# A change to a kernel

A Trainium2 kernel in raw Bass. Each change is traced through the code before it is run; then its result is given, and at the end why.

## The inputs

From the reference program:

~~~python
D_MODEL = 1024
BATCH = 1
SEQ = 512
DEPTH = 2
SSM_WIDTH = D_MODEL // 4
MLSTM_WIDTH = D_MODEL // 4
NSA_WIDTH = D_MODEL // 2
D_MIX = SSM_WIDTH + MLSTM_WIDTH + NSA_WIDTH
SSM_GROUP = 16
SSM_GROUPS = SSM_WIDTH // SSM_GROUP
SSM_STATE = 64
DT_MIN = 1e-3
DT_MAX = 1e-1
MLSTM_HEADS = 4
MLSTM_HEAD_DIM = MLSTM_WIDTH // MLSTM_HEADS
MLSTM_CHUNK = 128
MLSTM_CONV = 4
NSA_HEAD_DIM = 64
NSA_HEADS = NSA_WIDTH // NSA_HEAD_DIM
NSA_KV_GROUPS = 2
NSA_KV_WIDTH = NSA_KV_GROUPS * NSA_HEAD_DIM
CMP_BLOCK = 32
CMP_STRIDE = 16
CMP_HIDDEN = 256
SEL_BLOCK = 64
SEL_TOPN = 8
WINDOW = 256
Q_BLOCK = 128
FORCE_SCORE = 1e4
NEG_INF = -1e30
ROPE_THETA = 500000.0
ROPE_DIMS = NSA_HEAD_DIM // 4
D_FF = 4 * D_MODEL
EPS = 1e-6
D_IN = SSM_WIDTH + 4 * MLSTM_WIDTH + 2 * MLSTM_HEADS + NSA_WIDTH + 6 * NSA_KV_WIDTH + 3 * NSA_HEADS
kernel_name = 'hybrid_s5_mlstm_nsa_sandwich'
F32 = jnp.float32
~~~

The reference program's inputs, by name, type and shape:

~~~text
x: float32 [1, 512, 1024]
positions: int32 [1, 512]
ln_mix_pre: float32 [2, 1024]
ln_mix_post: float32 [2, 1024]
ln_mlp_pre: float32 [2, 1024]
ln_mlp_post: float32 [2, 1024]
w_in: float32 [2, 1024, 2592]
w_out: float32 [2, 1024, 1024]
ssm_lambda_re: float32 [2, 16, 64]
ssm_lambda_im: float32 [2, 16, 64]
ssm_b_re: float32 [2, 16, 64, 16]
ssm_b_im: float32 [2, 16, 64, 16]
ssm_c_re: float32 [2, 16, 16, 64]
ssm_c_im: float32 [2, 16, 16, 64]
ssm_d: float32 [2, 256]
ssm_log_dt: float32 [2, 16]
ssm_w_glu: float32 [2, 256, 256]
mlstm_conv: float32 [2, 4, 512]
mlstm_b_i: float32 [2, 4]
mlstm_b_f: float32 [2, 4]
cmp_pe_k: float32 [2, 32, 64]
cmp_w1_k: float32 [2, 2048, 256]
cmp_w2_k: float32 [2, 256, 64]
cmp_pe_v: float32 [2, 32, 64]
cmp_w1_v: float32 [2, 2048, 256]
cmp_w2_v: float32 [2, 256, 64]
gn_ssm: float32 [2, 256]
gn_mlstm: float32 [2, 256]
gn_nsa: float32 [2, 512]
mlp_w1: float32 [2, 1024, 4096]
mlp_w2: float32 [2, 4096, 1024]
~~~

## The kernel

This version passes the check below. Parts that the changes do not touch are left out, as marked.

~~~python
from contextlib import ExitStack
import concourse.bass as bass
from concourse import mybir
F32 = mybir.dt.float32
F32R = mybir.dt.float32r
I32 = mybir.dt.int32
ALU = mybir.AluOpType
ACT = mybir.ActivationFunctionType
AX = mybir.AxisListType.X
P = 128
DEPTH, D, T = 2, 1024, 512
NT = T // P
KD = D // P
SSM, MLS, NSA = D // 4, D // 4, D // 2
NG, GH, NP_ = 16, 16, 64
NJ = NG * NP_ // P
L = P
MH, HD, KCONV = 4, 64, 4
NH, NGR = NSA // HD, 2
R = NH // NGR
CB, CS_, CHID = 32, 16, 256
# ... lines 22 to 26 left out
THETA, ROT = 500000.0, HD // 8
D_IN = SSM + 4 * MLS + 2 * MH + NSA + 6 * NGR * HD + 3 * NH
ZF = SSM + 2 * MLS
ZT = D_IN - ZF
# ... lines 31 to 35 left out
R_PRE, R_MLP, R_GN, R_D, R_CONV = 0, 8, 16, 24, 26
# ... lines 37 to 48 left out
NRAW, NSPLIT = 6, 4
# ... lines 50 to 65 left out
def low(dve, g, fl, fh, sq_t, s):
    dve.wait_ge(s["f_hi"], g + 1)
    dve.tensor_tensor(fl[:, g % 16], sq_t[:, g % 2], fh[:, g % 16].bitcast(F32), ALU.subtract).then_inc(s["f_lo"], 1)
def weight_units(t, layer):
    units = []
    cols = [(0, 512), (512, ZF)] + [(ZF + a, min(ZF + a + 512, D_IN)) for a in range(0, ZT, 512)]
# ... lines 72 to 74 left out
    for name in ("cmp_w1_k", "cmp_w1_v"):
        for j in range(CB // 4):
            src = t[name][layer, 2 * j * P:(2 * j + 2) * P, :].rearrange("(j p) c -> p j c", p=P)
            units.append((src, "whole", 2 * CHID))
    for half in range(2):
        for k in range(KD):
            units.append((t["w_out"][layer, k * P:(k + 1) * P, half * 512:half * 512 + 512], "split", 512))
    for part in range(2):
        for c in range(4):
            for k in range(KD):
                a = part * FF // 2 + c * 512
                units.append((t["mlp_w1"][layer, k * P:(k + 1) * P, a:a + 512], "split", 512))
        for half in range(2):
            for k in range(FF // 2 // P):
                a = part * FF // 2 + k * P
                units.append((t["mlp_w2"][layer, a:a + P, half * 512:half * 512 + 512], "split", 512))
    return units, [b - a for a, b in cols]
def build(nc, t, out):
    ctx = ExitStack()
    with ctx:
        at = [nc.sbuf_base]
        place = {}
        def over(name, shape, under, dt=F32):
            return nc.alloc_sbuf_tensor_at(name, shape, dt, offset=place[under])
        def sb(name, shape, dt=F32):
            place[name] = at[0]
            size = 4
            for n in shape[1:]:
                size *= n
            size = (size + 31) // 32 * 32
            tensor = nc.alloc_sbuf_tensor_at(name, shape, dt, offset=at[0])
            at[0] += size
            return tensor
        at[0] = (at[0] + 31) // 32 * 32
        h = sb("h", [P, NT, D])
        xh = sb("xh", [P, KD, T], F32R)
        xl = sb("xl", [P, KD, T], F32R)
        raw = sb("raw", [P, NRAW, 512])
        wh = sb("wh", [P, NSPLIT, 512], F32R)
        wl = sb("wl", [P, NSPLIT, 512], F32R)
        fbuf = sb("fbuf", [P, NT, D])
        gpost = sb("gpost", [P, 2, D])
        junk = over("junk", [P, D], "xl")
        ident = sb("ident", [P, P])
# ... lines 119 to 142 left out
        dt8 = sb("dt8", [NROW, 2])
        gateb = sb("gateb", [MH, 2])
        wglu = sb("wglu", [P, 2, SSM])
# ... lines 146 to 152 stand in the diff
        su = sb("su", [P, 2, T])
        qkr = sb("qkr", [P, 4, KCONV - 1 + T])
        ytok = over("ytok", [P, NT, MLS + NSA], "fbuf")
        work = at[0]
        vr = sb("vr", [P, NJ, T])
        vi = over("vi", [P, NJ, T], "fbuf")
# ... lines 159 to 170 left out
        tred = over("tred", [P, NJ, L + 1], "fbuf")
# ... lines 172 to 177 left out
        so = sb("so", [P, NT, MLS])
        rows = over("rows", [MH, 8, T], "xl")
# ... lines 180 to 187 left out
        qa = over("qa", [P, NT, R, NGR, HD], "xh")
        flat = over("flat", [P, 2, CB // 2, NGR, NCMP], "xl")
        qh = sb("qh", [P, R, T], F32R)
        ql = sb("ql", [P, R, T], F32R)
        ksh = over("ksh", [P, 2, NGR, T], "qkr", F32R)
        ksl = sb("ksl", [P, 2, NGR, T], F32R)
        vsw = sb("vsw", [P, 2, NT, NGR, HD + 1])
        vca = sb("vca", [P, NGR, HD + 1])
        rtmp = sb("rtmp", [P, 4, NT * NH * ROT])
        hg = sb("hg", [P, 4, NGR * NCMP])
# ... lines 198 to 200 left out
        diag = over("diag", [P, 2, 3, R, P], "xl", F32R)
        place["behind diag"] = place["xl"] + 2 * 3 * R * P * 4
        kch = over("kch", [P, NGR, P], "behind diag", F32R)
        place["behind kch"] = place["behind diag"] + NGR * P * 4
# ... lines 205 to 211 stand in the diff
        fh = sb("fh", [P, FF // 2 // P, T], F32R)
        fl = sb("fl", [P, FF // 2 // P, T], F32R)
        act_t = sb("act_t", [P, 2, T])
        sq_t = sb("sq_t", [P, 2, T])
        mlp_end = at[0]
        ps = [ctx.enter_context(nc.psum_tensor(f"ps{n}", [P, 512], F32)) for n in range(8)]
        def sems(text):
            made = {name: ctx.enter_context(nc.semaphore(name)) for name in text.split()}
            numbers = [x.num for x in made.values()]
            assert numbers == list(range(numbers[0], numbers[0] + len(numbers)))
            return made, range(numbers[0], numbers[0] + len(numbers))
# ... lines 223 to 229 stand in the diff
            s5_ypre s5_gelu s5_glu s5_sig s5_sq s5_ms s5_rt
            m_pad m_conv m_qk m_gateT m_fx m_ln m_rows m_exp m_colT m_bc m_cols m_arg m_w m_s m_p m_kT m_kw
            m_va n_va m_chunk m_state m_nu m_so m_out
            n_rope n_qa n_qT n_q n_ql n_kT n_kh n_k n_flat n_hid n_kcT n_kch n_kc n_gate
            n_score n_max n_diag n_diag_rest n_shifted n_exp n_av n_o n_y
            g_sq g_ms g_rt g_y""")
        raw_landed = [s[f"raw_landed{n}"] for n in range(NRAW)]
        def chain(engine, semaphore):
            count = [0]
            def link(instruction):
                count[0] += 1
                instruction.then_inc(semaphore, 1)
                engine.wait_ge(semaphore, count[0])
            return link
        wmaskT_f = over("wmaskT_f", [P, 3, P], "z")
        cmaskT_f = over("cmaskT_f", [P, NT, P], "su")
        with nc.Block() as block:
# ... lines 247 to 253 left out
            def _(pool):
# ... lines 255 to 258 left out
                for tile, value in ((ident, 0.0), (mask, 0.0), (wmask, 0.0), (cmask, 0.0), (cvalid, 1.0), (nident, 0.0),
# ... lines 260 to 266 left out
                keep_where(ident[:], [[-1, P]], 0, 1, 1.0, ALU.not_equal)
# ... lines 268 to 287 left out
            def _(dve):
# ... lines 289 to 291 left out
                for parity in range(2):
                    link(dve.tensor_reduce(par[:, parity:parity + 1], bones[:, GH * parity:P:2 * GH], AX, ALU.add))
# ... lines 294 to 311 left out
        with nc.Fori(0, DEPTH) as layer:
            with nc.Block() as block:
# ... lines 314 to 316 left out
                order = {n: k for kind in (splits, wholes) for k, n in enumerate(kind)}
                N_SPLIT = len(splits)
# ... lines 319 to 322 left out
                blocks = []
# ... lines 324 to 334 left out
                B_IN, B_OUT = 0, 6
                B_UP, B_DOWN = (8, 14), (12, 18)
                N_IN = 6 * KD
                tile_of = [NT - 1 - v // NGR for v in range(NT * NGR)]
                att = [(v, kind, n) for v in range(NT * NGR) for kind, n in key_tiles(tile_of[v])]
                att_end = [sum(x[0] <= v for x in att) for v in range(NT * NGR)]
                LAG = 3
# ... lines 342 to 353 left out
                def _(sp):
                    def load(tile, src, slow=False):
                        params.append(sp.dma_start(tile, src, allow_slow_non_contiguous=slow).then_inc(s["params_landed"], 16))
# ... lines 357 to 369 left out
                    ):
                        load(prow[row:row + src.shape[0], :], src)
# ... lines 372 to 381 left out
                    load(gpost[:, 0], t["ln_mix_post"][layer].partition_broadcast(P))
                    load(gpost[:, 1], t["ln_mlp_post"][layer].partition_broadcast(P))
                    assert len(params) == N_PARAMS
                    for n, (src, kind, width) in enumerate(units):
                        if n >= NRAW:
                            before = n - NRAW
                            sp.wait_ge(s["w_lo" if units[before][1] == "split" else "whole_used"], order[before] + 1)
# ... lines 389 to 391 left out
                        sp.dma_start(tile, src).then_inc(raw_landed[n % NRAW], 16)
                @block.gpsimd
                def _(pool):
                    def split_low(k):
                        pool.wait_ge(s["w_hi"], k + 1)
                        n = splits[k]
                        width = units[n][2]
                        pool.tensor_tensor(wl[:, k % NSPLIT, 0:width], unit_tile(n), wh[:, k % NSPLIT, 0:width].bitcast(F32),
                                           ALU.subtract).then_inc(s["w_lo"], 1)
                    pool.memset(qkr[:, :, 0:KCONV - 1], 0.0).then_inc(s["m_pad"], 1)
                    for k in range(N_IN):
                        split_low(k)
                    pool.wait_ge(s["s5_ypre"], 2)
                    pool.wait_ge(s["evacuated"], 6)
                    pool.memset(va[:], 1.0).then_inc(s["m_va"], 1)
                    pool.wait_ge(s["m_va"], 1)
                    for i in range(NT):
                        pool.tensor_copy(va[:, i, :, 0:HD], z[:, i, ZV:ZV + MLS].rearrange("p (h d) -> p h d", h=MH)).then_inc(
# ... lines 410 to 415 left out
                    for n, a in enumerate((ZVS, ZVW)):
                        for i in range(NT):
                            pool_link(pool.tensor_copy(vsw[:, n, i, :, 0:HD],
                                                       z[:, i, a:a + GW].rearrange("p (g d) -> p g d", g=NGR)))
                    pool_link(pool.memset(vca[:], 0.0))
                    pool_link(pool.memset(vca[0:NCMP, :, HD:HD + 1], 1.0))
                    def diagonals(v):
                        slot = v % 2
                        pool.wait_ge(s["n_max"], R * (v + 1))
                        if v >= 2:
                            pool.wait_ge(s["n_shifted"], att_end[v - 2])
# ... lines 427 to 430 left out
                    def summed(v):
                        i, g = tile_of[v], v % NGR
                        to = ytok[:, i, MLS + g * R * HD:MLS + (g + 1) * R * HD].rearrange("p (r d) -> p r d", r=R)
                        pool.wait_ge(s["n_o"], v + 1)
# ... lines 435 to 448 stand in the diff
                    def split_high(k):
                        n = splits[k]
                        width = units[n][2]
                        landed(act, n)
# ... lines 453 to 465 stand in the diff
                                hooks[k - start]()
                        for k in sorted(after):
# ... lines 468 to 480 stand in the diff
                            act.activation(xh[:, k], ps[k][:], ACT.Identity, scale=pcol[:, gains + k:gains + k + 1]).then_inc(
                                s["x_hi"], 1)
                    def take_in(b):
                        product_done(act, b)
# ... lines 485 to 491 left out
                        elif b == 1:
# ... lines 493 to 498 left out
                        last.then_inc(s["evacuated"], 1)
                    def take_half(b):
                        product_done(act, b)
                        for i in range(NT):
                            last = act.activation(fbuf[:, i, 512 * (b % 2):512 * (b % 2) + 512], ps[4 * (b % 2) + i][:], ACT.Copy)
                        last.then_inc(s["evacuated"], 1)
# ... lines 505 to 510 left out
                        act.activation(small[:, S_COS], small[:, S_ABS], ACT.Sin, bias=consts[:, 0:1], scale=-1.0).then_inc(
                            s["s5_trig"], 1)
                    def s5_tables():
# ... lines 514 to 520 stand in the diff
                    for n in range(2):
                        act.wait_ge(s["s5_ypre"], n + 1)
                        act.activation(tmp[:, 2 + n], tmp[:, n], ACT.Gelu_apprx_tanh).then_inc(s["s5_gelu"], 1)
# ... lines 524 to 532 left out
                    act.activation(so[:], z[:, :, ZO:ZO + MLS], ACT.Sigmoid).then_inc(s["m_so"], 1)
# ... lines 534 to 543 left out
                    for i in range(NT):
                        act.activation(qa[:, i].rearrange("p r g d -> p g r d"),
                                       z[:, i, ZQ:ZQ + NSA].rearrange("p (g r d) -> p g r d", g=NGR, r=R),
                                       ACT.Copy).then_inc(s["n_qa"], 1)
                    for r in range(R):
                        act.wait_ge(s["n_qT"], r + 1)
                        act.activation(qh[:, r], ps[r][:], ACT.Copy).then_inc(s["n_q"], 1)
                    for n in range(2):
                        act.wait_ge(s["n_kT"], n + 1)
                        act.wait_ge(s["n_va"], 4)
                        for g in range(NGR):
                            rows_ = slice(g * HD, (g + 1) * HD)
                            last = act.activation(ksh[rows_, n, g], ps[4 + n][rows_, :], ACT.Copy)
                        last.then_inc(s["n_kh"], 1)
                    for n in range(4):
                        act.wait_ge(s["whole_used"], len(wholes) // 2 * (n // 2 + 1))
                        act.activation(hg[:, n], ps[n][:, 0:NGR * NCMP], ACT.Gelu_apprx_tanh).then_inc(s["n_hid"], 1)
                    act.wait_ge(s["n_kcT"], 1)
                    act.wait_ge(s["n_va"], N_VA)
                    for g in range(NGR):
# ... lines 564 to 579 stand in the diff
                        act.activation(xh[:, k], su[:, k], ACT.Copy).then_inc(s["x_hi"], 1)
                    for k in range(2, KD):
# ... lines 582 to 593 stand in the diff
                            for n in range(4):
                                f = 4 * (b - B_UP[part]) + n
                                g = 16 * part + f
                                if g >= 2:
                                    act.wait_ge(s["f_sq"], g - 1)
                                act.activation(act_t[:, g % 2], ps[4 * (b % 2) + n][:], ACT.Relu).then_inc(s["f_relu"], 1)
                                if g >= 1 and f >= 1:
                                    high(g - 1)
                            if b == B_UP[part] + 3:
                                high(16 * part + 15)
                        return take
                    def high(g):
                        act.wait_ge(s["f_sq"], g + 1)
# ... lines 607 to 626 stand in the diff
                    def pre_norm(n):
                        root_mean(n)
                        for i in range(NT):
                            dve.tensor_scalar(fbuf[:, i], h[:, i], stat[:, 1, i:i + 1], None, ALU.mult).then_inc(s["normed"], 1)
                    def turned_low(first, gains):
                        for k in range(KD):
                            dve.wait_ge(s["x_hi"], first + k + 1)
                            dve.scalar_tensor_tensor(xl[:, k], ps[k][:], pcol[:, gains + k:gains + k + 1], xh[:, k].bitcast(F32),
                                                     ALU.mult, ALU.subtract).then_inc(s["x_lo"], 1)
# ... lines 636 to 644 stand in the diff
                    dve.tensor_copy(prow[R_DT:R_DT + NJ, :].rearrange("j (g p) -> j g p", g=2),
                                    dt8[R_DT:R_DT + NJ, :].unsqueeze(2).to_broadcast([NJ, 2, NP_])).then_inc(s["cols_turned"], 1)
                    pre_norm(0)
# ... lines 648 to 657 left out
                    link(dve.tensor_scalar(sm_(S_RHI), sm_(S_R), ROUND13, None, ALU.add))
# ... lines 659 to 665 left out
                    link(tt(tred[:], tred[:], tang[:], ALU.add))
# ... lines 667 to 674 left out
                    link(tt(sm_(S_DEN), sm_(S_T0), sm_(S_T1), ALU.add))
                    link(dve.reciprocal(sm_(S_RDEN), sm_(S_DEN)))
                    link(dve.tensor_scalar(sm_(S_E), sm_(S_ARE), 1.0, None, ALU.subtract))
                    for out_, (a, b), op in ((S_GRE, (lr, li), ALU.add), (S_GIM, (li, lr), ALU.subtract)):
# ... lines 679 to 687 left out
                    for part, (a, b), op in ((0, (0, 1), ALU.add), (1, (1, 0), ALU.subtract)):
                        link(tt(t0, gre, bnat[:, a], ALU.mult))
                        link(tt(t1, gim, bnat[:, b], ALU.mult))
                        for g in range(2):
                            rows_ = slice(g * NP_, (g + 1) * NP_)
                            link(tt(bd[rows_, part, :, g * GH:(g + 1) * GH], t0[rows_], t1[rows_], op))
                    for part in range(2):
                        for c in range(2):
                            for g in range(2):
                                mine = par[:, 2 * part + g:2 * part + g + 1]
                                last = dve.tensor_scalar(cb[:, part, c, g * NP_:(g + 1) * NP_], cnat[:, part, c], mine, None,
                                                         ALU.mult)
                                if (part, c, g) != (1, 1, 1):
# ... lines 701 to 724 left out
                    for c in range(NT):
                        for j in range(NJ):
                            decay = sm_(S_MAG)[:, j:j + 1].to_broadcast([P, L])
                            for v, start in ((vr, S_IRE), (vi, S_IIM)):
                                part = v[:, j, c * L:(c + 1) * L]
# ... lines 730 to 740 left out
                    for j in range(NJ):
# ... lines 742 to 748 left out
                        tt(vi[:, j], tmp[:, 2], tmp[:, 3], ALU.add).then_inc(s["s5_x"], 1)
                        dve.wait_ge(s["s5_x"], j + 1)
                    dve.wait_ge(s["s5_x"], NJ)
                    for n in range(2):
                        dve.wait_ge(s["s5_y"], n + 1)
                        dve.scalar_tensor_tensor(tmp[:, n], su[:, n], pcol[:, R_D + n:R_D + n + 1], ps[4 + n][:], ALU.mult,
                                                 ALU.add).then_inc(s["s5_ypre"], 1)
# ... lines 756 to 812 left out
                    for c in range(NT):
# ... lines 814 to 818 left out
                        if c < NT - 1:
                            dve.wait_ge(s["m_state"], 2 * c - 1)
                            for a in range(2):
                                dve.scalar_tensor_tensor(cst[:, a], cst[:, a], dec[:, a, c:c + 1], ps[2][:, a * W1:(a + 1) * W1],
                                                         ALU.mult, ALU.add).then_inc(s["m_state"], 1)
# ... lines 824 to 826 left out
                        tt(nu[:, c], mtmp[:], ps[0][:, 0:MH * W1].rearrange("p (n d) -> p n d", n=MH), ALU.add).then_inc(
# ... lines 828 to 839 left out
                    def rope(x, heads):
                        shape = [P, NT, heads, ROT]
# ... lines 842 to 857 left out
                    for r in range(R):
                        dve.wait_ge(s["n_q"], r + 1)
                        tt(ql[:, r], ps[r][:], qh[:, r].bitcast(F32), ALU.subtract).then_inc(s["n_ql"], 1)
# ... lines 861 to 866 left out
                    for kv, pe_row in ((0, R_PEK), (1, R_PEV)):
                        dve.wait_ge(s["n_kT"], 3 + kv)
                        for g in range(NGR):
                            src = ps[6 + kv][g * HD:(g + 1) * HD, :].rearrange("p (m q) -> p q m", q=CS_)
                            for q in range(2):
                                to = slice(q * HD, (q + 1) * HD)
                                for half in range(2):
                                    js = slice(half * 8, half * 8 + 8)
                                    last = tt(flat[to, kv, js, g, :], src[:, q::2, half:half + NCMP],
                                              pcol[to, pe_row + half * 8:pe_row + half * 8 + 8].unsqueeze(2).to_broadcast(
                                                  [HD, 8, NCMP]), ALU.add)
                        last.then_inc(s["n_flat"], 1)
                    dve.wait_ge(s["n_kch"], 1)
                    for g in range(NGR):
                        rows_ = slice(g * HD, (g + 1) * HD)
                        tt(kcl[rows_, g, 0:NCMP], ps[4][rows_, 0:NCMP], kch[rows_, g, 0:NCMP].bitcast(F32), ALU.subtract)
                    dve.tensor_copy(vca[0:NCMP, :, 0:HD], ps[5][0:NCMP, 0:GW].rearrange(
                        "p (g d) -> p g d", g=NGR)).then_inc(s["n_kc"], 1)
                    dve.wait_ge(s["n_gate"], 1)
                    def maxima(v, r):
                        i, slot = tile_of[v], v % 4
# ... lines 888 to 897 left out
                        ):
                            last = dve.tensor_tensor_reduce(scores_, scores_, msk, 1.0, 3 * NEG,
                                                            ALU.add, ALU.max, am[:, slot, 3 * r + kind:3 * r + kind + 1])
                        last.then_inc(s["n_max"], 1)
                    def diagonals(v):
                        slot = v % 2
                        if v >= 2:
                            dve.wait_ge(s["n_shifted"], att_end[v - 2])
# ... lines 906 to 909 left out
                    def gated(v):
                        i, g, slot = tile_of[v], v % NGR, v % 2
                        dve.wait_ge(s["n_av"], att_end[v])
                        if v >= 2:
                            dve.wait_ge(s["n_y"], 2 * (v - 1))
# ... lines 915 to 931 left out
                    for n in range(len(att) + LAG):
                        if n - LAG + 1 in att_end:
                            gated(att_end.index(n - LAG + 1))
                        for v, r in maxima_after.get(n, ()):
                            maxima(v, r)
# ... lines 937 to 950 stand in the diff
                        dve.wait_ge(s["x_hi"], KD + k + 1)
                        tt(xl[:, k], su[:, k], xh[:, k].bitcast(F32), ALU.subtract).then_inc(s["x_lo"], 1)
                    for k in range(2, KD):
# ... lines 954 to 959 stand in the diff
                    turned_low(2 * KD, R_MLP)
                    for part in range(2):
                        for g in range(16 * part, 16 * part + 16):
                            b, n = B_UP[part] + g % 16 // 4, g % 4
                            dve.wait_ge(s["f_relu"], g + 1)
                            if g >= 2:
                                dve.wait_ge(s["f_lo"], g - 1)
                            dve.scalar_tensor_tensor(sq_t[:, g % 2], ps[4 * (b % 2) + n][:], 0.0, act_t[:, g % 2], ALU.max,
                                                     ALU.mult).then_inc(s["f_sq"], 1)
                            if g % 16:
                                low(dve, g - 1, fl, fh, sq_t, s)
                        low(dve, 16 * part + 15, fl, fh, sq_t, s)
                    for half in range(2):
                        b = B_DOWN[1] + half
# ... lines 974 to 985 stand in the diff
                        for k in range(deep):
# ... lines 987 to 992 stand in the diff
                                    for m, (w, x) in enumerate(((wh, hi), (wh, lo), (wl, hi))):
                                        last = pe.matmul(ps[group + n][:], w[:, slot, cols], x[:, k], start=k == 0 and m == 0,
                                                         stop=k == deep - 1 and m == 2)
                            else:
                                for i in range(NT):
                                    rows_ = slice(i * P, (i + 1) * P)
                                    for m, (x, w) in enumerate(((hi, wh), (hi, wl), (lo, wh))):
# ... lines 1000 to 1023 stand in the diff
                        last = pe.transpose(ps[0][:, n * P:(n + 1) * P],
                                            bd[:, n // 2, 4 * (n % 2):4 * (n % 2) + 4].rearrange("p j c -> p (j c)"), ident[:])
                    last.then_inc(s["s5_natT"], 1)
                    for n in range(4):
                        last = pe.transpose(ps[1][:, n * P:(n + 1) * P], cb[:, n // 2, n % 2], ident[:])
                    last.then_inc(s["s5_natT"], 1)
                    pe.wait_ge(s["s5_mats"], 1)
                    for j in range(NJ):
                        if j >= 2:
                            pe.wait_ge(s["s5_rot"], j - 1)
                        rows_ = slice(32 * (j % 4), 32 * (j % 4) + 32)
                        for part in range(2):
                            last = pe.matmul(ps[2 * (j % 2) + part][:], bT[rows_, 2 * part + j // 4], su[rows_, j // 4],
                                             start=True, stop=True)
                        last.then_inc(s["s5_bu"], 1)
                    for n in range(2):
                        for q in range(4):
                            rows_ = slice(32 * q, 32 * q + 32)
                            pe.wait_ge(s["s5_x"], 4 * n + q + 1)
                            for part, v in enumerate((vr, vi)):
                                last = pe.matmul(ps[4 + n][rows_, :], cT[:, part, n, rows_], v[:, 4 * n + q], start=part == 0,
                                                 stop=part == 1)
# ... lines 1046 to 1054 left out
                    for n, a in enumerate((ZI, ZFG)):
                        for i in range(NT):
                            last = pe.transpose(ps[n][0:MH, i * P:(i + 1) * P], z[:, i, a:a + MH], ident[:])
                    last.then_inc(s["m_gateT"], 1)
                    pe.wait_ge(s["m_exp"], 1)
                    for a, row in enumerate((0, 5, 6, 7)):
                        for c in range(NT):
                            col = (a * NT + c) * MH
                            pe.transpose(ps[2][:, col:col + MH], rows[:, row, c * L:(c + 1) * L], ident[0:MH, 0:MH])
# ... lines 1064 to 1070 left out
                    for n in range(2):
                        for c in range(NT):
                            last = pe.transpose(ps[n][:, c * L:(c + 1) * L], qk[:, 2 + n, c * L:(c + 1) * L], ident[:])
                        last.then_inc(s["m_kT"], 1)
                    for head in range(MH):
                        pe.wait_ge(s["m_arg"], head + 1)
                        rows_ = slice(HD * (head % 2), HD * (head % 2) + HD)
                        for c in range(NT):
                            span = slice(c * L, (c + 1) * L)
# ... lines 1080 to 1086 left out
                    for c in range(NT):
# ... lines 1088 to 1091 left out
                        for head in range(MH):
# ... lines 1093 to 1095 left out
                            cols = slice(head * W1, (head + 1) * W1)
                            last = pe.matmul(ps[0][:, cols], wT[:, head, span], va[:, c, head], start=True, stop=True)
                            if c:
                                cols = slice(head // 2 * W1, (head // 2 + 1) * W1)
# ... lines 1100 to 1117 left out
                    for k, n in enumerate(wholes):
# ... lines 1119 to 1129 left out
                        last.then_inc(s["whole_used"], 1)
# ... lines 1131 to 1141 left out
                    def scores(v, r):
# ... lines 1143 to 1146 left out
                        q = qh[:, r, i * P:(i + 1) * P]
# ... lines 1148 to 1152 left out
                    def shifted(n):
                        v, kind, tile = att[n]
                        i, g, slot = tile_of[v], v % NGR, v % 2
                        cols = slice(tile * P, (tile + 1) * P)
# ... lines 1157 to 1162 left out
                        bank = ps[2 + n % 4][:].rearrange("p (r q) -> p r q", r=R)
                        if kind == COMPRESSED:
                            kh, kl = kch[:, g], kcl[:, g]
                        else:
                            kh, kl = (x[:, kind - SELECTED, g, cols] for x in (ksh, ksl))
                        q_high, q_low = (x[:, :, i * P:(i + 1) * P] for x in (qh, ql))
                        pe.matmul(bank, kh, q_high, start=True, stop=False)
                        pe.matmul(bank, kh, q_low, start=False, stop=False)
                        pe.matmul(bank, kl, q_high, start=False, stop=False)
# ... lines 1172 to 1174 left out
                        elif tile == i:
                            msk = wmaskT[:, 2]
                        elif kind == WINDOW and tile == i - WIN // P:
                            msk = wmaskT[:, 0]
                        if msk is not None:
                            pe.matmul(bank, identr[:], msk.unsqueeze(1).to_broadcast([P, R, P]), start=False, stop=False)
                        pe.matmul(bank, onesr[:], diag[:, slot, kind], start=False, stop=True).then_inc(
                            s["n_shifted"], 1)
                    def values(n):
                        v, kind, tile = att[n]
                        g = v % NGR
                        pe.wait_ge(s["n_exp"], n + 1)
                        first = n == 0 or att[n - 1][0] != v
                        if first and v:
                            pe.wait_ge(s["n_o"], v)
                        final = n + 1 == att_end[v]
# ... lines 1191 to 1200 left out
                    for n in range(len(att) + LAG):
                        if n < len(att):
                            shifted(n)
                        under_way = n < len(att) and n >= LAG and att[n - LAG][0] == att[n][0]
                        if under_way:
                            for v, r in maxima_after.get(n, ()):
                                scores(v, r)
                        if n >= LAG:
                            values(n - LAG)
# ... lines 1210 to 1234 stand in the diff
            def _(sp):
                sp.dma_start(out[0].rearrange("(i p) d -> p i d", p=P), h[:]).then_inc(once["stored"], 16)
                sp.wait_ge(once["stored"], 16)
def kernel(**inputs):
# ... lines 1239 to 1243 left out
    for name, value in inputs.items():
        a = np.ascontiguousarray(value)
        arrays[f"in_{name}"] = a
        tensors[name] = nc.dram_tensor(f"in_{name}", a.shape, mybir.dt.from_np(a.dtype), kind="ExternalInput").ap()
# ... lines 1248 to 1251 left out
~~~

## The check

Each version is built for the chip and then run in the instruction-level simulator with its race detector on. The run must end, and the outputs must be finite and agree with the reference within bounds. A version can fail by a data race, a semaphore race, a deadlock, NaN or inf, wrong values, a read of memory that it has not written, or a refusal by the build. The simulator fills memory that was never written with NaN and refuses most reads of bytes that still belong to an earlier tile. The race detector takes semaphore waits and drains, with what follows from them, as order. Queue order serves between TensorE's matmuls and transposes, except in the row-tile case below; on another engine it does not order a compute instruction's write after an earlier compute instruction's read, whatever the distance. It also counts as data races, when nothing orders them, two engines on one PSUM bank and 32-partition quadrant, reads included; two matmuls from different row tiles of one tiling mode into one bank and quadrant; and two Pool instructions in which different Q7 cores both read or both write the same 16 partitions, the cores being counted from each operand's start partition. A wait on an engine's compute instruction covers its earlier compute instructions. Most reads of SBUF or PSUM bytes last written under another tensor's name are refused, padding included.

## Change 1, to the kernel above

~~~diff
--- before.py
+++ after.py
@@ -146,7 +146,7 @@
         w2c = sb("w2c", [P, 2, 2, HD])
         bnat = sb("bnat", [P, 2, NJ, GH])
         cnat = sb("cnat", [P, 2, 2, NP_])
-        stat = sb("stat", [P, 3, NT])
+        stat = sb("stat", [P, 4, NT])
         small = sb("small", [P, 24, NJ])
         shared = at[0]
         z = sb("z", [P, NT, ZT])
@@ -205,7 +205,7 @@
         kcl = over("kcl", [P, NGR, P], "behind kch", F32R)
         pT = over("pT", [P, 4, R, P], "xh")
         prod = sb("prod", [P, 2, R, 3, HD])
-        gsq = over("gsq", [P, NT, MLS + NSA], "qh")
+        gsq = over("gsq", [P, NT, MLS + NSA], "z")
         gst = over("gst", [P, 3, NT, 12], "mtmp")
         nsa_end = at[0]
         at[0] = shared
@@ -223,7 +223,7 @@
         once, _ = sems("x_landed pool_made rope_ready rope_trig setup_steps stored")
         s, layer_sems = sems("""
             params_landed raw_landed0 raw_landed1 raw_landed2 raw_landed3 raw_landed4 raw_landed5
-            w_hi w_lo w_used whole_used evacuated evac_added
+            w_hi w_lo w_used whole_used evacuated f_sum f_gain
             act_steps dve_steps cols_turned cols_ready ssq msq rms normed turned x_hi x_lo h_new
             f_relu f_sq f_hi f_lo
             s5_dt s5_ang s5_trig s5_phase s5_table s5_nat s5_natT s5_mats s5_bu s5_rot s5_x s5_y
@@ -435,14 +435,22 @@
                         pool.tensor_tensor(to, prod[:, v % 2, :, 0], prod[:, v % 2, :, 1], ALU.add).then_inc(s["n_y"], 1)
                         pool.wait_ge(s["n_y"], 2 * v + 1)
                         pool.tensor_tensor(to, to, prod[:, v % 2, :, 2], ALU.add).then_inc(s["n_y"], 1)
+                    for k in range(N_IN, N_IN + NSPLIT - 1):
+                        split_low(k)
                     diagonals(0)
                     for n in range(len(att) + LAG):
                         if n - LAG + 1 in att_end:
                             summed(att_end.index(n - LAG + 1))
                         for v in diagonals_after.get(n, ()):
                             diagonals(v)
-                    for k in range(N_IN, N_SPLIT):
+                    for k in range(N_IN + NSPLIT - 1, N_SPLIT):
                         split_low(k)
+                    for half in range(2):
+                        for i in range(NT):
+                            piece = fbuf[:, i, 512 * half:512 * half + 512]
+                            pool.wait_ge(s["ssq"], 5 * NT + NT * half + i - NT + 1)
+                            pool.tensor_tensor(piece, piece, gpost[:, 1, 512 * half:512 * half + 512],
+                                               ALU.mult).then_inc(s["f_gain"], 1)
                 @block.scalar
                 def _(act):
                     link = chain(act, s["act_steps"])
@@ -453,13 +461,14 @@
                         if k >= NSPLIT:
                             act.wait_ge(s["w_used"], k - NSPLIT + 1)
                         act.activation(wh[:, k % NSPLIT, 0:width], unit_tile(n), ACT.Copy).then_inc(s["w_hi"], 1)
-                    def splits_for(block_numbers, evacuate, hooks=()):
+                    def splits_for(block_numbers, evacuate, hooks=(), done=0):
                         start = blocks[block_numbers[0]][0]
                         end = blocks[block_numbers[-1]][0] + blocks[block_numbers[-1]][1]
                         after = {blocks[b][0] + blocks[b][1] + NSPLIT - 1: b for b in block_numbers}
                         hooks = dict(hooks)
                         for k in range(start, end):
-                            split_high(k)
+                            if k - start >= done:
+                                split_high(k)
                             if k in after:
                                 evacuate(after.pop(k))
                             if k - start in hooks:
@@ -468,13 +477,21 @@
                             evacuate(after[k])
                     def product_done(engine, b):
                         engine.wait_ge(s["w_used"], blocks[b][0] + blocks[b][1])
-                    def mean_squares(n, src):
-                        for i in range(NT):
-                            if n or i:
-                                act.wait_ge(s["ssq"], NT * n + i)
-                            act.activation(junk[:], src[:, i], ACT.Square, accum_out=stat[:, 0, i:i + 1]).then_inc(s["ssq"], 1)
+                    squared = [0]
+                    def square(src, into):
+                        if squared[0]:
+                            act.wait_ge(s["ssq"], squared[0])
+                        act.activation(junk[:, 0:src.shape[-1]], src, ACT.Square, accum_out=into).then_inc(s["ssq"], 1)
+                        squared[0] += 1
+                    def root(n):
                         act.wait_ge(s["msq"], n + 1)
                         act.activation(stat[:, 2, :], stat[:, 1, :], ACT.Sqrt).then_inc(s["rms"], 1)
+                    def mean_squares(n):
+                        for i in range(NT):
+                            if n:
+                                act.wait_ge(s["h_new"], i + 1)
+                            square(h[:, i], stat[:, 0, i:i + 1])
+                        root(n)
                     def turned_high(first, gains, count0):
                         for k in range(KD):
                             act.wait_ge(s["turned"], first + k + 1)
@@ -514,7 +531,7 @@
                         act.wait_ge(s["s5_phase"], 2)
                         act.activation(stab[:], tred[:], ACT.Sin).then_inc(s["s5_table"], 1)
                         act.activation(ctab[:], tang[:], ACT.Sin, bias=consts[:, 0:1], scale=-1.0).then_inc(s["s5_table"], 1)
-                    mean_squares(0, h)
+                    mean_squares(0)
                     act.wait_ge(s["cols_ready"], 1)
                     turned_high(0, R_PRE, 0)
                     splits_for(range(B_IN, B_OUT), take_in, {14: s5_dt, 22: s5_tables})
@@ -564,16 +581,20 @@
                         rows_ = slice(g * HD, (g + 1) * HD)
                         last = act.activation(kch[rows_, g, 0:NCMP], ps[4][rows_, 0:NCMP], ACT.Copy)
                     last.then_inc(s["n_kch"], 1)
+                    def head_squares(v):
+                        act.wait_ge(s["n_y"], 2 * (v + 1))
+                        act.activation(gsq[:, tile_of[v]], ytok[:, tile_of[v]], ACT.Square).then_inc(s["g_sq"], 1)
+                    for k in range(N_IN, N_IN + NSPLIT - 1):
+                        split_high(k)
                     for n in range(len(att)):
                         act.wait_ge(s["n_shifted"], n + 1)
                         if n >= 4:
                             act.wait_ge(s["n_av"], n - 3)
                         act.activation(pT[:, n % 4], ps[2 + n % 4][:].rearrange("p (r q) -> p r q", r=R), ACT.Exp,
                                        scale=HD ** -0.5).then_inc(s["n_exp"], 1)
-                    for i in range(NT):
-                        act.wait_ge(s["n_y"], 2 * NT * NGR)
-                        act.wait_ge(s["n_shifted"], len(att))
-                        act.activation(gsq[:, i], ytok[:, i], ACT.Square).then_inc(s["g_sq"], 1)
+                        if n - LAG - 2 in att_end[1:-1:NGR]:
+                            head_squares(att_end.index(n - LAG - 2))
+                    head_squares(NT * NGR - 1)
                     act.wait_ge(s["g_ms"], 1)
                     act.activation(gst[:, 1], gst[:, 0], ACT.Sqrt).then_inc(s["g_rt"], 1)
                     for k in range(2):
@@ -582,12 +603,22 @@
                         act.wait_ge(s["turned"], KD + k - 1)
                         act.activation(xh[:, k], ps[k][:], ACT.Identity, scale=pcol[:, R_GN + k:R_GN + k + 1]).then_inc(
                             s["x_hi"], 1)
-                    splits_for(range(B_OUT, B_OUT + 2), take_half)
-                    act.wait_ge(s["evacuated"], 8)
-                    mean_squares(1, fbuf)
-                    act.wait_ge(s["h_new"], NT)
-                    mean_squares(2, h)
-                    turned_high(2 * KD - 2, R_MLP, 0)
+                    def take_out(b):
+                        product_done(act, b)
+                        half = b - B_OUT
+                        for i in range(NT):
+                            square(ps[4 * (b % 2) + i][:], stat[:, 3 * half, i:i + 1])
+                        if half == 1:
+                            root(1)
+                            mean_squares(2)
+                            turned_high(2 * KD - 2, R_MLP, 0)
+                    def take_down(b):
+                        half = b - B_DOWN[1]
+                        for i in range(NT):
+                            act.wait_ge(s["f_sum"], NT * half + i + 1)
+                            square(fbuf[:, i, 512 * half:512 * half + 512], stat[:, 3 * half, i:i + 1])
+                        if half == 1:
+                            root(3)
                     def take_up(part):
                         def take(b):
                             product_done(act, b)
@@ -607,20 +638,28 @@
                         if g == 16:
                             product_done(act, B_DOWN[0] + 1)
                         act.activation(fh[:, g % 16], sq_t[:, g % 2], ACT.Copy).then_inc(s["f_hi"], 1)
-                    def nothing(b):
-                        pass
-                    for part in range(2):
-                        splits_for(range(B_UP[part], B_UP[part] + 4), take_up(part))
-                        splits_for(range(B_DOWN[part], B_DOWN[part] + 2), take_half if part == 0 else nothing)
-                    act.wait_ge(s["evac_added"], 2)
-                    mean_squares(3, fbuf)
+                    def take(b):
+                        if b < B_UP[0]:
+                            take_out(b)
+                        elif b < B_DOWN[0]:
+                            take_up(0)(b)
+                        elif b < B_UP[1]:
+                            take_half(b)
+                        elif b < B_DOWN[1]:
+                            take_up(1)(b)
+                        else:
+                            take_down(b)
+                    splits_for(range(B_OUT, len(blocks)), take, done=NSPLIT - 1)
                 @block.vector
                 def _(dve):
                     link = chain(dve, s["dve_steps"])
                     def tt(out_, a, b, op):
                         return dve.tensor_tensor(out_, a, b, op)
+                    SQUARES = (NT, 3 * NT, 4 * NT, 6 * NT)
                     def root_mean(n):
-                        dve.wait_ge(s["ssq"], NT * (n + 1))
+                        dve.wait_ge(s["ssq"], SQUARES[n])
+                        if n % 2:
+                            link(tt(stat[:, 0, :], stat[:, 0, :], stat[:, 3, :], ALU.add))
                         dve.tensor_scalar(stat[:, 1, :], stat[:, 0, :], 1.0 / D, EPS, ALU.mult, ALU.add).then_inc(s["msq"], 1)
                         dve.wait_ge(s["rms"], n + 1)
                         link(dve.reciprocal(stat[:, 1, :], stat[:, 2, :]))
@@ -636,9 +675,10 @@
                     def post_norm(n, which):
                         root_mean(n)
                         for i in range(NT):
-                            link(dve.scalar_tensor_tensor(fbuf[:, i], fbuf[:, i], stat[:, 1, i:i + 1], gpost[:, which],
-                                                          ALU.mult, ALU.mult))
-                            tt(h[:, i], h[:, i], fbuf[:, i], ALU.add).then_inc(s["h_new"], 1)
+                            if which:
+                                dve.wait_ge(s["f_gain"], NT + i + 1)
+                            dve.scalar_tensor_tensor(h[:, i], fbuf[:, i], stat[:, 1, i:i + 1], h[:, i], ALU.mult,
+                                                     ALU.add).then_inc(s["h_new"], 1)
                     def sm_(n):
                         return small[:, n]
                     dve.wait_ge(s["params_landed"], 16 * N_PARAMS)
@@ -937,14 +977,14 @@
                         for v in diagonals_after.get(n, ()):
                             diagonals(v)
                     heads = MH + NH
-                    for i in range(NT):
-                        dve.wait_ge(s["g_sq"], i + 1)
+                    for n, i in enumerate(tile_of[::NGR]):
+                        dve.wait_ge(s["g_sq"], n + 1)
                         last = dve.tensor_reduce(gst[:, 2, i], gsq[:, i].rearrange("p (n d) -> p n d", d=HD), AX, ALU.add)
                     link(last)
                     dve.tensor_scalar(gst[:, 0], gst[:, 2], 1.0 / HD, EPS, ALU.mult, ALU.add).then_inc(s["g_ms"], 1)
                     dve.wait_ge(s["g_rt"], 1)
                     link(dve.reciprocal(gst[:, 2], gst[:, 1]))
-                    for i in range(NT):
+                    for i in tile_of[::NGR]:
                         yt = ytok[:, i].rearrange("p (n d) -> p n d", d=HD)
                         tt(yt, yt, gst[:, 2, i].unsqueeze(2).to_broadcast([P, heads, HD]), ALU.mult).then_inc(s["g_y"], 1)
                     for k in range(2):
@@ -954,6 +994,13 @@
                         dve.wait_ge(s["x_hi"], KD + k + 1)
                         dve.scalar_tensor_tensor(xl[:, k], ps[k][:], pcol[:, R_GN + k:R_GN + k + 1], xh[:, k].bitcast(F32),
                                                  ALU.mult, ALU.subtract).then_inc(s["x_lo"], 1)
+                    for half in range(2):
+                        b = B_OUT + half
+                        dve.wait_ge(s["w_used"], blocks[b][0] + blocks[b][1])
+                        for i in range(NT):
+                            cols = slice(512 * half, 512 * half + 512)
+                            last = tt(fbuf[:, i, cols], ps[4 * (b % 2) + i][:], gpost[:, 0, cols], ALU.mult)
+                    link(last)
                     post_norm(1, 0)
                     dve.wait_ge(s["h_new"], NT)
                     pre_norm(2)
@@ -974,12 +1021,11 @@
                         dve.wait_ge(s["w_used"], blocks[b][0] + blocks[b][1])
                         for i in range(NT):
                             into = fbuf[:, i, 512 * half:512 * half + 512]
-                            last = tt(into, into, ps[4 * (b % 2) + i][:], ALU.add)
-                        last.then_inc(s["evac_added"], 1)
+                            tt(into, into, ps[4 * (b % 2) + i][:], ALU.add).then_inc(s["f_sum"], 1)
                     post_norm(3, 1)
                 @block.tensor
                 def _(pe):
-                    def product(b):
+                    def product(b, inputs=None):
                         first, deep, on_features, width = blocks[b]
                         group = 4 * (b % 2)
                         hi, lo = (fh, fl) if b in (B_DOWN[0], B_DOWN[0] + 1, B_DOWN[1], B_DOWN[1] + 1) else (xh, xl)
@@ -987,6 +1033,8 @@
                             unit = first + k
                             slot = unit % NSPLIT
                             pe.wait_ge(s["w_lo"], unit + 1)
+                            if inputs:
+                                pe.wait_ge(s[inputs[0]], inputs[1] + k + 1)
                             if on_features:
                                 for n in range(width // P):
                                     cols = slice(n * P, (n + 1) * P)
@@ -1000,24 +1048,21 @@
                                         last = pe.matmul(ps[group + i][:, 0:width], x[:, k, rows_], w[:, slot, 0:width],
                                                          start=k == 0 and m == 0, stop=k == deep - 1 and m == 2)
                             last.then_inc(s["w_used"], 1)
-                    def turn(src, k0, count, used):
-                        for k in range(count):
-                            for i in range(NT):
-                                last = pe.transpose(ps[k0 + k][:, i * P:(i + 1) * P], src[:, i, k * P:(k + 1) * P], ident[:])
-                            last.then_inc(s["turned"], 1)
+                    def turn(src, bank, count, ready, before, order=range(NT)):
+                        for n, i in enumerate(order):
+                            pe.wait_ge(s[ready], before + n + 1)
+                            for k in range(count):
+                                last = pe.transpose(ps[bank + k][:, i * P:(i + 1) * P], src[:, i, k * P:(k + 1) * P], ident[:])
+                                if n == NT - 1:
+                                    last.then_inc(s["turned"], 1)
                     pe.wait_ge(s["cols_turned"], 1)
                     pe.transpose(ps[7][:, 0:NROW], prow[:], ident[0:NROW, 0:NROW]).then_inc(s["cols_turned"], 1)
-                    pe.wait_ge(s["normed"], NT)
-                    turn(fbuf, 0, KD - 1, 0)
                     pe.wait_ge(s["cols_ready"], 1)
-                    for i in range(NT):
-                        last = pe.transpose(ps[7][:, i * P:(i + 1) * P], fbuf[:, i, 7 * P:8 * P], ident[:])
-                    last.then_inc(s["turned"], 1)
-                    pe.wait_ge(s["x_lo"], KD)
+                    turn(fbuf, 0, KD, "normed", 0)
                     for b in range(B_OUT):
                         if b >= 2:
                             pe.wait_ge(s["evacuated"], b - 1)
-                        product(b)
+                        product(b, ("x_lo", 0) if b == 0 else None)
                     pe.wait_ge(s["evacuated"], B_OUT)
                     pe.wait_ge(s["s5_nat"], 1)
                     for n in range(4):
@@ -1210,25 +1255,21 @@
                         if not under_way:
                             for v, r in maxima_after.get(n, ()):
                                 scores(v, r)
-                    pe.wait_ge(s["g_y"], NT)
-                    turn(ytok, 2, KD - 2, 0)
-                    pe.wait_ge(s["x_lo"], 2 * KD)
+                    turn(ytok, 2, KD - 2, "g_y", 0, tile_of[::NGR])
                     for b in range(B_OUT, B_OUT + 2):
-                        product(b)
-                    pe.wait_ge(s["normed"], 2 * NT)
-                    turn(fbuf, 0, KD, 0)
-                    pe.wait_ge(s["x_lo"], 3 * KD)
+                        product(b, ("x_lo", KD) if b == B_OUT else None)
+                    turn(fbuf, 0, KD, "normed", NT)
                     for part in range(2):
                         for n in range(4):
                             b = B_UP[part] + n
                             if part and n < 2:
-                                pe.wait_ge(s["evacuated"], 9 + n)
+                                pe.wait_ge(s["evacuated"], B_OUT + n + 1)
                             elif n >= 2:
                                 pe.wait_ge(s["f_sq"], 16 * part + 4 * (n - 1))
-                            product(b)
-                        pe.wait_ge(s["f_lo"], 16 * (part + 1))
-                        for b in (B_DOWN[part], B_DOWN[part] + 1):
-                            product(b)
+                            product(b, ("x_lo", 2 * KD) if b == B_UP[0] else None)
+                        pe.wait_ge(s["f_sq"], 16 * part + 12)
+                        product(B_DOWN[part], ("f_lo", 16 * part))
+                        product(B_DOWN[part] + 1)
             nc.multi_engine_barrier(list(nc.engines), sems_to_clear=layer_sems)
         with nc.Block() as block:
             @block.sync
~~~

### Trace

1. The diff in order.
- `stat` grows from 3 to 4 rows, 16 bytes per partition.
- `gsq` moves from over `qh` to over `z`.
- Semaphore `evac_added` goes; `f_sum` and `f_gain` come.
- Pool: units 48 to 50 are split before `diagonals(0)`. New `gpost[:, 1]` multiplies of `fbuf` at the tail increment `f_gain`.
- ACT: `splits_for` gains `done`; `square`, `root` and `mean_squares(n)` replace the old routine; `junk` is sliced.
- ACT attention: `head_squares(v)` runs inside the loop. `take_out` and `take_down` square halves, from PSUM and from `fbuf`. One `splits_for` covers blocks 6 to 19.
- DVE: `root_mean` sums `stat` rows 0 and 3; `post_norm` is one instruction per tile; the tile order of `g_sq` and `g_y` changes; output products are multiplied by gain straight from PSUM; `f_sum` is incremented per tile.
- PE: `product(b, inputs)` waits per k; `turn` runs tile-outer; whole-stage waits on `x_lo` and `f_lo` become per-k waits.

2. Sizes and operands. ZT = 2592 - 768 = 1824, so `z` takes 4*1824*4 = 29184 bytes and `gsq` takes 4*768*4 = 12288, which fits inside it. `stat` goes from 48 to 64 bytes, which is 64 either way once `sb` rounds to 32, so it takes no more space. The Pool gain multiply has only SBUF operands, so it is legal. The DVE multiply has one PSUM input and one SBUF input, also legal. The space question closes.

3. The `ssq` counts. `mean_squares(0)` gives 4, `take_out` twice gives 12, `mean_squares(2)` gives 16, `take_down` twice gives 24. `SQUARES = (4, 12, 16, 24)` agrees. The Pool wait is `20 + 4*half + i - 4 + 1`: 17 for half 0, i = 0, and 24 for half 1, i = 3. Those are the square numbers of those pieces, so each gain follows its own square. `f_gain` at `NT + i + 1` covers both halves of tile i. This closes.

4. Unit prefetch. ACT splits 48, 49 and 50 before attention, and `done=NSPLIT - 1` = 3 skips them later. Pool waits `w_hi` at 49 to 51, which ACT supplies before its attention loop. `split_high(48)` waits `w_used` >= 45, reached in the input products. No cycle is visible here.

5. The first `turn(fbuf, 0, KD, "normed", 0)`. For i = 0 it waits `normed` >= 1 and writes columns 0:128 of banks 0 to 7; at i = 3 it increments `turned` for each bank. Bank 7 was used for `prow`; `pe.wait_ge(s["cols_ready"], 1)` now stands ahead of the turn. The banks then hold k = 0 to 7 for `xh` and `xl`.

6. The first product. The old code had `pe.wait_ge(s["x_lo"], KD)` before any product. The new one is `product(b, ("x_lo", 0) if b == 0 else None)`, and inside it `pe.wait_ge(s[inputs[0]], inputs[1] + k + 1)`. At k = 0 it waits `w_lo` >= 1 and `x_lo` >= 1. `group = 4 * (b % 2)` = 0, and with width 512 the k = 0 trip writes `ps[0]` to `ps[3]`, on either branch of `on_features`. Are banks 1, 2 and 3 free by then?

7. Who still reads banks 1 to 3? ACT reads them in `turned_high(0, R_PRE, 0)`, all eight before `split_high(0)` in program order. `w_lo` >= 1 follows `w_hi` >= 1, and a wait on an ACT instruction covers its earlier ones, so the ACT reads are ordered before the product.

8. The DVE reads are `dve.scalar_tensor_tensor(xl[:, k], ps[k][:], ...)`, each incrementing `x_lo`. PE has waited only for `x_lo` >= 1, which covers k = 0. The reads of `ps[1]`, `ps[2]` and `ps[3]` complete at `x_lo` 2, 3 and 4. Could `w_lo` cover them? Pool's `split_low(0)` waits only `w_hi`, and ACT's `turned_high` waits only `turned`, so neither carries a DVE step. Nothing orders PE's first write of `ps[1]` after the DVE read of `ps[1]`. Even if DVE is usually ahead in time, the detector takes only waits and drains as order. The Trainium skill's PSUM page says TensorE and VectorE on one bank and quadrant together is a collision, which is this pair. The suspicion stands.

9. The second place is B_OUT = 6, group 0. `turn(ytok, 2, KD - 2, ...)` puts k = 2 to 7 in banks 2 to 7. `product(6)` at k = 0 waits `x_lo` >= KD + 1 = 9, and writes `ps[0]` to `ps[3]`. ACT and DVE read `ps[2]` and `ps[3]` for k = 2 and 3 later, with DVE completing at `x_lo` 11 and 12. The weights of unit 48 were split before attention, so `w_lo` no longer holds PE back at all. Here even the ACT reads are uncovered, and a real overwrite is likely.

10. The third place is block 8, after `turn(fbuf, 0, KD, "normed", NT)`. `product(8)` at k = 0 waits `x_lo` >= 17 and writes banks 0 to 3, while the DVE reads for k = 1 to 3 need 18 to 20. It is the same fault.

11. `junk` is `over("junk", [P, D], "xl")`. `take_out(6)` runs after `split_high(59)`, with `w_used` >= 56, and writes `junk[:, 0:512]`, the bytes of `xl[:, 0]`. `product(7)`, units 56 to 63, reads `lo` = `xl`, and its unit 56 reads `xl[:, 0]`. The ACT write is held only by units up to 55 being used, so it is unordered with that PE read. Formerly the squares waited `evacuated` >= 8. This is a second kind of race, in SBUF, met only after step 8's.

12. The down products wait `f_lo` at `16 * part + k + 1` per k and `f_sq` at `16 * part + 12` before starting. Block 12 uses banks 0 to 3, and `f_sq` 12 covers features of block 10, the last user of those banks. Its banks are freed properly, in contrast to the `x_lo` cases. Block 13 uses banks 4 to 7; block 12's last k waits `f_lo` 16, which follows every `f_sq`. Both close.

13. `gsq` over `z` is written while attention runs. The `z` reads by Pool for `vsw` precede it, since `n_y` comes from later Pool instructions. The gate reads sit in lines left out, so nothing is claimed there.

14. Weighing. The earliest fault is in layer 0: PE's first matmul group overwrites banks 1 to 3 while only the DVE read of bank 0 is covered. It is missing order on every schedule. The B_OUT case and the `junk` write over `xl` come later and are of the same class. The forecast is a data race on PSUM banks between the first product and the DVE split of `xl`.

Verdict before the run: it fails with a data race (chance of passing: 3 in 100).

### Result

The version failed with a data race.

~~~text
PsumBankConflict: PSUM bank conflict (core 0): PE WRITE(ps1) and the earlier DVE READ(ps1) both use PSUM bank 1, partitions 0-31, and nothing orders them: the earlier instruction is DVE instruction #28 and engine PE is only synchronized with DVE instructions through #27.
Prior Instruction I-3153 : DVE TensorScalarPtr wait:S[x_hi]>=2 out=[dt.float32r@xl_51_set+512:[[4096, 128], [1, 512]]] in=[dt.float32@ps1_set:[[512, 128], [1, 512]], dt.float32@pcol_82_set+1:[[104, 128], [1, 1]], dt.float32@xh_50_set+512:[[4096, 128], [1, 512]]] op0=AluOpType.mult reverse0=False op1=AluOpType.subtract reverse1=False apply_transpose=False is_tensor_scalar_addr=False is_scalar_tensor_tensor=True is_tensor_tensor_scan=False negate_second_output=False  update:S[x_lo]++1
Current Instruction I-4294 :  PE Matmult out=[dt.float32@ps1_set:[[512, 128], [1, 512]]] in=[dt.float32r@xh_50_set:[[4096, 128], [1, 512]], dt.float32r@wh_53_set+128:[[2048, 128], [1, 128]]] start_tensor_calc=True stop_tensor_calc=False tile_size=(128, 128) tile_position=(0, 0) 
~~~

## Trying a fix

Step 8 found it: DVE #28 reads `ps1` for `x_lo` 2, while PE is synchronized through #27. A repair needs `x_lo` base + 4 first. Likewise mended: step 11's `junk`, and `take_out` squares sharing banks with DVE's unordered gain reads.

~~~diff
--- before.py
+++ after.py
@@ -479,8 +479,8 @@
                         engine.wait_ge(s["w_used"], blocks[b][0] + blocks[b][1])
                     squared = [0]
-                    def square(src, into):
+                    def square(src, into, waste=junk):
                         if squared[0]:
                             act.wait_ge(s["ssq"], squared[0])
-                        act.activation(junk[:, 0:src.shape[-1]], src, ACT.Square, accum_out=into).then_inc(s["ssq"], 1)
+                        act.activation(waste[:, 0:src.shape[-1]], src, ACT.Square, accum_out=into).then_inc(s["ssq"], 1)
                         squared[0] += 1
                     def root(n):
@@ -608,5 +608,5 @@
                         half = b - B_OUT
                         for i in range(NT):
-                            square(ps[4 * (b % 2) + i][:], stat[:, 3 * half, i:i + 1])
+                            square(ps[4 * (b % 2) + i][:], stat[:, 3 * half, i:i + 1], act_t[:, 0])
                         if half == 1:
                             root(1)
@@ -1000,4 +1000,5 @@
                         for i in range(NT):
                             cols = slice(512 * half, 512 * half + 512)
+                            dve.wait_ge(s["ssq"], NT + NT * half + i + 1)
                             last = tt(fbuf[:, i, cols], ps[4 * (b % 2) + i][:], gpost[:, 0, cols], ALU.mult)
                     link(last)
@@ -1035,5 +1036,5 @@
                             pe.wait_ge(s["w_lo"], unit + 1)
                             if inputs:
-                                pe.wait_ge(s[inputs[0]], inputs[1] + k + 1)
+                                pe.wait_ge(s[inputs[0]], inputs[1] + max(k + 1, NT))
                             if on_features:
                                 for n in range(width // P):
~~~

Four `x_lo` steps cover banks 0 to 3 at blocks 0, 6 and 8. The waits on `ssq` 5 to 12 put each DVE bank read after its ACT square. `act_t` lies in storage whose attention tenants are finished by `w_used` 56, and no space is added. The new waits appear to close no cycle. The remaining risk is `gsq` over `z`, should an unprinted gate read still use those bytes. Chance of passing: 80 in 100.

The patched version passed the check.

The run confirms the patched set as a whole; no hunk was run alone, and the patched version was not run on a chip. It cures the fault. It gives up the ACT and DVE overlap on one bank, and at blocks 0, 6 and 8 trips 0 to 2 now wait for the fourth `x_lo` step; later trips keep their wait per k. The raised floor adds nothing to the down products: `f_sq` 12 or 28 already implies more than four `f_lo` steps. The claim about storage under `act_t` rests partly on left-out lines.

## Why change 1 failed

The deciding rule is the check's: two engines on one PSUM bank and quadrant need an order, reads included. Before the change `pe.wait_ge(s["x_lo"], KD)` protected the first product's writes.

The same rule covers the squares in `take_out`. ACT and DVE both waited only for `w_used`, then both read `ps[4 * (b % 2) + i]`. For `junk` the rule is that of SBUF: a write needs an order after another engine's earlier reads of those bytes. The old squares had it from `product_done` in `take_half` for block 7, ACT's wait on `w_used` 64, which stood ahead of `evacuated` 8.

The Trainium skill's PSUM page says such an overlap raises `PSUM_COLLISION` and spoils reads. A PE write that comes first would also overwrite the transposed tile before DVE reads it. The values on a chip could therefore be wrong; this was not run.

The trace in hindsight. The forecast was right. Steps 6 to 8 decided it. Step 8 says too much with "neither carries a DVE step": ACT's wait on `turned` does carry earlier DVE steps through `normed`, only not the `xl` reads. Steps 9 and 10 name the same gap at blocks 6 and 8; the patched version closes both, though the message does not show them. Step 10 names only DVE reads, but ACT's are open there too, since units 64 to 67 are split before `turned_high`. Step 11's `junk` write over `xl` is likewise a fault that the message does not show; writing the squares to `act_t[:, 0]` removes it.

The trace missed one hazard: after the same `w_used` wait, ACT squares and DVE multiplies the same bank, unordered. The patched version makes DVE wait for `ssq` 5 to 12. Step 13 left the gate reads of `z` open on left-out lines; the passing run reported no fault there.

To carry over. When a whole-stage wait becomes one wait per k, check what the first trip writes as well as what it reads: here trip 0 writes four PSUM banks, so the count, or another wait, must cover the earlier readers of all four.
